# A change to a kernel

A Trainium2 kernel in Tile for eight cores. Each change is traced through the code before it is run; then its result is given, and at the end why.

## The inputs

From the reference program:

~~~python
D_MODEL = 1024
BATCH = 1
SEQ = 512
DEPTH = 1
HEAD_DIM = 64
A_HEADS = 8
A_KV_HEADS = 2
B_HEADS = 8
B_KV_HEADS = 2
WINDOW = 128
BLOCK = 128
GRID_W = 64
ROPE_THETA = 10000.0
N_EXPERTS = 32
TOP_K = 4
D_FF = 1024
MOE_BLOCK = 128
SWIGLU_LIMIT = 7.0
SWIGLU_ALPHA = 1.702
LN_EPS = 1e-5
RMS_EPS = 1e-6
NEG_INF = -1e30
DN_ALPHA = (2.0 * DEPTH) ** 0.25
DN_BETA = (8.0 * DEPTH) ** -0.25
A_Q = A_HEADS * HEAD_DIM
A_KV = A_KV_HEADS * HEAD_DIM
B_Q = B_HEADS * HEAD_DIM
B_KV = B_KV_HEADS * HEAD_DIM
IN_SPLITS = (A_Q, A_KV, A_KV, B_Q, B_KV, B_KV, D_MODEL, D_MODEL)
IN_WIDTH = sum(IN_SPLITS)
IN_OFFSETS = tuple(int(o) for o in np.cumsum(IN_SPLITS)[:-1])
ALIBI_SLOPES = tuple(2.0 ** (-8.0 * (h + 1) / A_HEADS) for h in range(A_HEADS))
kernel_name = "hybrid_window_grid_attn_moe_deepnorm"
~~~

The reference program's inputs, by name, type and shape, before any split over the cores:

~~~text
x: bfloat16 [1, 512, 1024]
ln0_g: bfloat16 [1024]
ln0_b: bfloat16 [1024]
w_in: bfloat16 [1, 1024, 3584]
a_sink: bfloat16 [1, 8]
b_q_norm: bfloat16 [1, 64]
b_k_norm: bfloat16 [1, 64]
w_branch_a: bfloat16 [1, 512, 1024]
w_branch_b: bfloat16 [1, 512, 1024]
w_out: bfloat16 [1, 1024, 1024]
ln1_g: bfloat16 [1, 1024]
ln1_b: bfloat16 [1, 1024]
w_router: bfloat16 [1, 1024, 32]
b_router: bfloat16 [1, 32]
w_gate: bfloat16 [1, 32, 1024, 1024]
b_gate: bfloat16 [1, 32, 1024]
w_up: bfloat16 [1, 32, 1024, 1024]
b_up: bfloat16 [1, 32, 1024]
w_down: bfloat16 [1, 32, 1024, 1024]
b_down: bfloat16 [1, 32, 1024]
ln2_g: bfloat16 [1, 1024]
ln2_b: bfloat16 [1, 1024]
~~~

## The kernel

This version passes the check below. Parts that the changes do not touch are left out, as marked.

~~~python
import numpy as np
import concourse.bass as bass
from concourse import mybir
F32 = mybir.dt.float32
BF = mybir.dt.bfloat16
ALU = mybir.AluOpType
ACTF = mybir.ActivationFunctionType
AX = mybir.AxisListType
CORES = ("core_a", "core_b", "hbm")
GROUP = [list(range(8))]
ALPHA = 2.0 ** 0.25
NEG = -1e30
CAP = 128
def input_shard_spec():
    e = (None, CORES, None, None)
    b = (None, CORES, None)
    return {"w_gate": e, "w_up": e, "w_down": e, "b_gate": b, "b_up": b}
def _tables():
    tok = np.arange(512)
    row, col = tok // 64, tok % 64
    inv = 10000.0 ** (-np.arange(16, dtype=np.float64) * (2.0 / 32))
    ang_r = (row[:, None] * inv[None, :]).reshape(4, 128, 16).transpose(1, 0, 2).reshape(128, 64)
    ang_c = (col[:, None] * inv[None, :])[:128]
    ang = np.concatenate([ang_r, ang_c], 1)
    f32 = np.concatenate([np.cos(ang), np.sin(ang)], 1).astype(np.float32)
    return f32, (2.0 ** -(np.arange(8) + 1.0)).astype(np.float32).reshape(1, 8)
def build(tc, ins, outs):
# ... lines 28 to 37 left out
    cst = es.enter_context(tc.tile_pool(name="cst", bufs=1))
    wpool = es.enter_context(tc.tile_pool(name="wp", bufs=13))
    es_p = ExitStack()
    ps = [es_p.enter_context(tc.tile_pool(name="psA", bufs=1, space=bass.MemoryType.PSUM))]
    nbufs = {"bank": 5, "sm": 2, "o": 1}
    def bank(shape, dt=F32, name="bank", tag="bank"):
        return ps[0].tile(shape, dt, name=name, tag=tag, bufs=nbufs[tag])
    def small(shape, dt=F32, name="small"):
        return bank(shape, dt, name, "sm")
    def unit(name):
        return [wpool.tile([128, 4, 1024], BF, name=f"{name}{i}", tag="unit") for i in range(2)]
# ... lines 49 to 52 left out
    pa1 = es_1.enter_context(tc.tile_pool(name="pa1", bufs=1))
    pa = es_a.enter_context(tc.tile_pool(name="pa", bufs=1))
    xt = pa1.tile([128, 4, 1024], BF, name="xt")
    wi = pa1.tile([128, 8, 640], BF, name="wi")
    x_nat = x.rearrange("(t p) d -> p t d", p=128)
    def wslice(dst0, off, n):
        nc.sync.dma_start(out=wi[:, :, dst0:dst0 + n], in_=w_in[:, :, bass.ds(off, n)])
    tf = cst.tile([128, f32t.shape[1]], F32, name="tf")
    tb = cst.tile([128, 640], BF, name="tb")
    ident, selr, ones, tri, iota = [tb[:, i * 128:(i + 1) * 128] for i in range(5)]
    nc.gpsimd.memset(ones, 1.0)
    nc.gpsimd.affine_select(out=ident, in_=ones, pattern=[[1, 128]], base=0, channel_multiplier=-1, compare_op=ALU.is_equal, fill=0.0)
    gbr = pa1.tile([16, 128], BF, name="gbr")
    gbr1 = pa1.tile([16, 128], BF, name="gbr1")
    grow = pa1.tile([1, 192], BF, name="grow")
# ... lines 68 to 85 left out
    biasA = cst.tile([128, 384], BF, name="biasA")
    nc.gpsimd.iota(biasA[:], pattern=[[-1, 384]], base=128, channel_multiplier=1, allow_small_or_imprecise_dtypes=True)
    nc.gpsimd.affine_select(out=selr[0:6, :], in_=ones[0:6, :], pattern=[[0, 128]], base=-4, channel_multiplier=1, compare_op=ALU.is_ge, fill=0.0)
    xo = cst.tile([128, 512], BF, name="xo")
    wr = cst.tile([128, 8, 32], BF, name="wr")
    brow = cst.tile([1, 32], BF, name="brow")
    bdn = cst.tile([32, 1024], BF, name="bdn")
    bgr = cst.tile([64, 128], BF, name="bgr")
    brows = cst.tile([128, 1024], BF, name="brows")
    nc.gpsimd.memset(brows[:], 0.0)
    nc.gpsimd.memset(brows[32:33, :], 1.0)
    vrow = cst.tile([8, 512], BF, name="vrow")
    vb = [cst.tile([128, 512], BF, name=nm_) for nm_ in ("g0b", "b0b", "g1b", "b1b", "g2b", "b2b")]
# ... lines 99 to 116 left out
    def stream(dst, src):
        d = nc.sync.dma_start(out=dst, in_=src)
        n_ = len(chain)
        depth = 8 if n_ < 18 else 4 if n_ < 76 else 6
        if len(chain) >= depth:
            tc.add_manual_dep(d.ins, chain[-depth].ins.name,
                              mybir.DependencyInfo(mybir.DependencyClass.Sync, mybir.DependencyReason.DATA),
                              reason="bounded backlog")
        chain.append(d)
        for _ in range(min(len(smalls), 1 if len(chain) % 5 else 2)):
            dst_, src_ = smalls.pop(0)
            nc.sync.dma_start(out=dst_, in_=src_)
    def stream_mat(dst, m):
        v = m.rearrange("(k p) n -> p k n", p=128)
        for k in range(8):
            stream(dst[k // 4][:, k % 4, :], v[:, k, :])
# ... lines 133 to 140 left out
    seltw = cst.tile([128, 256], BF, name="seltw")
    selt = seltw[:].rearrange("p (t m) -> p t m", t=4)
    hmf = cst.tile([128, 2, 64], F32, name="hmf")
    halfm = hmf[:].rearrange("p a b -> p (a b)")
    idf = cst.tile([128, 128], F32, name="idf")
    identf = idf[:]
    mhalf = cst.tile([128, 8], F32, name="mhalf")
    nc.vector.memset(mhalf[:], -0.5)
    def rsqrt(o, v, n):
        nc.gpsimd.tensor_tensor(out=o, in0=v, in1=mhalf[:, 0:n], op=ALU.pow)
    xT = pa.tile([128, 8, 512], BF, name="xT")
    st6 = pa1.tile([128, 4, 2, 6], F32, name="st6")
    mv = pa1.tile([128, 4, 2], F32, name="mv")
    gcf = cst.tile([128, 4, 8], F32, name="gcf")
    gb4 = cst.tile([128, 8, 4], BF, name="gb4")
    nat = pa.tile([128, 4, 6, 64], BF, name="nat")
    kA = pa.tile([128, 512], BF, name="kA")
    nc.gpsimd.memset(nat[:, :, 5, :], 0.0)
    nc.gpsimd.memset(kA[64:128, :], 0.0)
    warm = cst.tile([1, 8], F32, name="warm")
# ... lines 161 to 163 left out
    def warm_pe(n):
        for _ in range(n):
            tc.keep_in_program_order(nc.tensor.matmul(heat0[:], lhsT=ones, rhs=ones.unsqueeze(1).broadcast_to([128, 4, 128]), start=True, stop=True))
# ... lines 167 to 171 left out
        nc.scalar.copy(out=xT[:, :, t * 128:(t + 1) * 128], in_=tp[:])
# ... lines 173 to 182 left out
    gqk = pa1.tile([128, 2, 64], F32, name="gqk")
    nc.scalar.copy(out=gqk[:].rearrange("p a d -> p (a d)"), in_=gqs[:])
    for t in range(4):
        nc.vector.bn_aggr(out=mv[:, t, :], in_=st6[:, t, :, :])
    rstd = pa.tile([128, 4], F32, name="rstd")
    vep = pa1.tile([128, 4], F32, name="vep")
    sv = pa1.tile([128, 4, 3], F32, name="sv")
    nc.vector.tensor_scalar(out=vep[:], in0=mv[:, :, 1], scalar1=1e-5, scalar2=None, op0=ALU.add)
    nc.vector.tensor_scalar(out=sv[:, :, 0], in0=mv[:, :, 0], scalar1=-1.0, scalar2=None, op0=ALU.mult)
    wp_ = pa.tile([128, 8, 640], BF, name="wpr")
    wl = pa.tile([128, 8, 128], BF, name="wl")
# ... lines 194 to 198 left out
    st6r = pa1.tile([128, 4, 3, 2], BF, name="st6r")
# ... lines 200 to 203 left out
    shi = pa.tile([4, 640], BF, name="shi")
    slo = pa.tile([4, 640], BF, name="slo")
    def fold_act(c0, c1):
        for k in range(8):
            nc.scalar.activation(wp_[:, k, c0:c1], wi[:, k, c0:c1], ACTF.Copy, scale=gcf[:, 0, k:k + 1])
    def colsum(c0, c1):
        sA = small([4, 512], name="sA")
        n = c1 - c0
        for k in range(8):
            nc.tensor.matmul(sA[:, 0:n], lhsT=gb4[:, k, :], rhs=wi[:, k, c0:c1], start=(k == 0), stop=(k == 7))
        nc.scalar.copy(out=shi[:, c0:c1], in_=sA[:, 0:n])
        nc.vector.tensor_sub(out=slo[:, c0:c1], in0=sA[:, 0:n], in1=shi[:, c0:c1])
# ... lines 216 to 223 left out
    skc = cst.tile([128, 2], F32, name="skc")
    nc.vector.tensor_copy(out=skc[:], in_=skp[:])
    nsk = cst.tile([128, 2], F32, name="nsk")
# ... lines 227 to 233 left out
    rows = pa.tile([6, 512], BF, name="rows")
    nc.scalar.copy(out=rows[:], in_=rp[:])
# ... lines 236 to 241 left out
    cosG = pa.tile([128, 4, 2, 64], F32, name="cosG")
    sinG = pa.tile([128, 4, 2, 64], F32, name="sinG")
    gsw = pa1.tile([128, 2, 64], F32, name="gsw")
# ... lines 245 to 249 left out
        for tg, gsrc, dst in ((trig[0], gqk, cosG), (trig[1], gsw, sinG)):
# ... lines 251 to 262 left out
    nc.gpsimd.tensor_copy(out=identf, in_=ident)
    def spread(i, dst):
        bp = bank([128, 512], name="bp")
        for h in range(2):
            mm = (nc.tensor.matmul(bp[h * 64:(h + 1) * 64, :], lhsT=ident[0:8, 2 * i - 4 + h:2 * i - 3 + h].broadcast_to([8, 64]), rhs=vrow[:], start=True, stop=True))
            if i < 4:
                tc.keep_in_program_order(mm)
        nc.scalar.copy(out=dst[:], in_=bp[:])
    gps1 = small([128, 2, 8], BF, name="gps1")
    nc.tensor.transpose(gps1[:].rearrange("p a k -> p (a k)"), gbr1[:], ident[0:16, 0:16])
    nc.vector.tensor_copy(out=gcf[:, 2:4], in_=gps1[:])
    wrf = cst.tile([128, 8, 2, 32], F32, name="wrf")
    onesf = cst.tile([128, 128], F32, name="onesf")
    nc.gpsimd.memset(onesf[:], 1.0)
    epsr = cst.tile([1, 2, 2], F32, name="epsr")
# ... lines 278 to 280 left out
    for i in range(2):
        nc.gpsimd.tensor_mul(out=wrf[:, :, i, :], in0=wr[:], in1=gcf[:, 2 + i, :].unsqueeze(2).broadcast_to([128, 8, 32]))
    pa2 = es_a.enter_context(tc.tile_pool(name="pa2", bufs=1, reuse_waits="tile"))
    R = pa.tile([128, 512], F32, name="R")
    Rp = small([128, 512], name="Rp")
    nc.tensor.matmul(Rp[:], lhsT=selr[0:6, :], rhs=rows[:], start=True, stop=True)
    colsum(256, 384)
    vt = pa.tile([128, 4, 128], BF, name="vt")
    sq = pa.tile([128, 4, 2, 64], F32, name="sq")
    ms = pa.tile([128, 4, 2], F32, name="ms")
    fs = pa.tile([128, 4, 2], F32, name="fs")
    t1 = pa.tile([128, 4, 128], F32, name="t1")
    t2 = pa.tile([128, 4, 128], F32, name="t2")
    qk = pa.tile([128, 4, 2, 64], F32, name="qk", tag="sq")
    for hh in range(2):
        hs = slice(hh * 2, hh * 2 + 2)
        pq = pns[hh][:, :, 0:128]
        nc.scalar.activation(sq[:, hs].rearrange("p t q d -> p t (q d)"), pq, ACTF.Square)
        nc.vector.tensor_mul(out=t1[:, hs], in0=pq, in1=cosG[:, hs].rearrange("p t q d -> p t (q d)"))
        pqv = pq.rearrange("p t (b s j) -> p t b s j", s=2, j=16)
        sg = sinG[:, hs].rearrange("p t q (b s j) -> p t (q b) s j", s=2, j=16)
        t2v = t2[:, hs].rearrange("p t (b s j) -> p t b s j", s=2, j=16)
        for s in range(2):
            nc.vector.tensor_mul(out=t2v[:, :, :, s, :], in0=pqv[:, :, :, 1 - s, :], in1=sg[:, :, :, s, :])
        if hh == 0:
            nc.scalar.copy(out=R[:], in_=Rp[:])
    rsb = rstd[:].unsqueeze(2).broadcast_to([128, 4, 2])
    nc.vector.reduce_sum(out=ms[:], in_=sq[:], axis=AX.X)
    nc.vector.tensor_mul(out=ms[:], in0=ms[:], in1=rsb)
# ... lines 310 to 315 left out
    qkA = pa.tile([128, 512], BF, name="qkA")
    def colproj(c0):
        pt = bank([128, 512], name="pt")
        for k in range(8):
            nc.tensor.matmul(pt[:], lhsT=wp_[:, k, c0:c0 + 128], rhs=xT[:, k, :], start=(k == 0), stop=False)
        for sx in (shi, slo):
            nc.tensor.matmul(pt[:], lhsT=sx[:, c0:c0 + 128], rhs=rows[0:4, :], start=False, stop=(sx is slo))
        return pt
    pA = colproj(256)
    nc.vector.scalar_tensor_tensor(out=qkA[:], in0=pA[:], scalar=0.125, in1=R[:], op0=ALU.mult, op1=ALU.mult)
    nc.vector.tensor_mul(out=kA[0:64, :], in0=pA[64:128, :], in1=R[64:128, :])
    def stats(nm, me, nq, ei):
        pm = bank([128, 2], name="pm")
        pin = tc.keep_in_program_order if nm == "l1" else lambda i: i
        pin(nc.tensor.matmul(pm[:], lhsT=onesf[0:1, :], rhs=epsr[:, ei, :], start=True, stop=False))
        for q in range(nq):
            pin(nc.tensor.matmul(pm[:], lhsT=halfm, rhs=me[:, q, :], start=False, stop=(q == nq - 1)))
        nmu = cst.tile([128, 1], F32, name=nm + "nmu")
        var = cst.tile([128, 1], F32, name=nm + "var")
        rr = cst.tile([128, 1], F32, name=nm + "rr")
        nc.vector.tensor_scalar(out=nmu[:], in0=pm[:, 0:1], scalar1=-1.0, scalar2=None, op0=ALU.mult)
        nc.vector.scalar_tensor_tensor(out=var[:], in0=nmu[:], scalar=pm[:, 0:1], in1=pm[:, 1:2], op0=ALU.mult, op1=ALU.add)
        rsqrt(rr[:], var[:], 1)
        return nmu, rr
    me0 = cst.tile([128, 1, 2], F32, name="me0")
    xoj = cst.tile([128, 512], BF, name="xoj", tag="sqj2")
    xoq = cst.tile([128, 512], BF, name="xoq", tag="sqj")
# ... lines 343 to 345 left out
    h0a = cst.tile([128, 512], F32, name="h0a", tag="ha")
    nc.gpsimd.tensor_scalar(out=h0a[:], in0=xo[:], scalar1=nmu0[:, 0:1], scalar2=rr0[:, 0:1], op0=ALU.add, op1=ALU.mult)
    nc.gpsimd.affine_select(out=tri, in_=ones, pattern=[[1, 128]], base=0, channel_multiplier=-1, compare_op=ALU.is_gt, fill=0.0)
    nc.gpsimd.iota(iota, pattern=[[1, 128]], base=0, channel_multiplier=0, allow_small_or_imprecise_dtypes=True)
    nc.gpsimd.memset(seltw[:], 0.0)
    o_ps = bank([128, 512], name="o_ps", tag="o")
# ... lines 352 to 354 left out
    def span(kind, t):
        if kind == "B":
            return 0, 4
        return max(t - 1, 0), min(t + 2, 4)
    def scores(i):
# ... lines 360 to 362 left out
        if kind == "B":
            nc.tensor.matmul(sc[:], lhsT=qT[:, t * 128:(t + 1) * 128], rhs=kT[:], start=True, stop=False)
            nc.tensor.matmul(sc[:], lhsT=qlT[:, t * 128:(t + 1) * 128], rhs=kT[:], start=False, stop=True)
        else:
            n = (k1 - k0) * 128
            off = (k0 - (t - 1)) * 128
            nc.tensor.matmul(sc[:, 0:n], lhsT=qkA[:, t * 128:(t + 1) * 128], rhs=kA[:, k0 * 128:k1 * 128], start=True, stop=False)
            nc.tensor.matmul(sc[:, 0:n], lhsT=ident, rhs=biasA[:, off:off + n], start=False, stop=True)
        sc_of[i] = sc
    soft = {}
    def attend1(i):
# ... lines 374 to 376 left out
        nm = pa2.tile([128, 1], F32, name="nm", bufs=4)
        mx = pa2.tile([128, 1], F32, name="mx", bufs=4)
        nc.vector.reduce_max(out=mx[:], in_=sc[:, 0:n], axis=AX.X)
        if kind == "A":
            nc.vector.tensor_scalar(out=nm[:], in0=mx[:], scalar1=-1.0, scalar2=nsink, op0=ALU.mult, op1=ALU.min)
        else:
            nc.vector.tensor_scalar(out=nm[:], in0=mx[:], scalar1=-1.0, scalar2=None, op0=ALU.mult)
        pr = wsc[0][:, b3, :]
        sm = pa2.tile([128, 1], F32, name="sm", bufs=4)
        nc.scalar.activation(pr[:, 0:n], sc[:, 0:n], ACTF.Exp, bias=nm[:, 0:1], accum_out=sm[:, 0:1])
        if kind == "A":
            es_ = pa2.tile([128, 1], F32, name="es_", bufs=2)
            nc.scalar.activation(es_[:], sink, ACTF.Exp, bias=nm[:, 0:1])
        soft[i] = (pr, sm, es_ if kind == "A" else None)
    def attend2(i):
        kind, t = order[i]
        k0, k1 = span(kind, t)
        nk, n, b3 = k1 - k0, (k1 - k0) * 128, i % 3
        pr, sm, es_ = soft.pop(i)
        pn_ = wsc[0][:, 3 + b3, :]
        pS = wsc[0][:, 6 + b3, :].rearrange("p (j q) -> p j q", j=4)
        if kind == "A":
            nc.vector.tensor_add(out=sm[:], in0=sm[:], in1=es_[:])
        ri = pa2.tile([128, 1], F32, name="ri", bufs=4)
        nc.vector.reciprocal(out=ri[:], in_=sm[:])
        nc.vector.tensor_scalar(out=pn_[:, 0:n], in0=pr[:, 0:n], scalar1=ri[:, 0:1], scalar2=None, op0=ALU.mult)
        pT = small([128, 4, 128], BF, name="pT")
        for j in range(nk):
            nc.tensor.transpose(pT[:, j, :], pn_[:, j * 128:(j + 1) * 128], ident)
        nc.scalar.copy(out=pS[:, 0:nk, :], in_=pT[:, 0:nk, :])
        c0 = 0 if kind == "A" else 64
        for j in range(nk):
            nc.tensor.matmul(o_ps[c0:c0 + 64, t * 128:(t + 1) * 128], lhsT=vt[:, k0 + j, c0:c0 + 64], rhs=pS[:, j, :], start=(j == 0), stop=(j == nk - 1))
    scx = pa1.tile([128, 4, 1024], BF, name="scx", tag="xt")
    gat = scx[:, 0, :].rearrange("p (i f) -> p i f", i=2)
    grecv = scx[:, 1, :].rearrange("p (r i f) -> p r i f", r=8, i=2)
    def gate(i):
        pg = colproj(384 + 128 * i)
        gt = pa2.tile([128, 512], F32, name="gt", tag="gt", bufs=2)
        nc.vector.tensor_mul(out=gt[:], in0=pg[:], in1=R[:])
        return gt
    fold_act(384, 640)
# ... lines 419 to 421 left out
    wsc.append(pa1.tile([128, 10, 512], BF, name="wsc", tag="wi"))
    nc.vector.tensor_mul(out=fs[:], in0=fs[:], in1=rsb)
    nc.vector.tensor_scalar(out=fs[:, :, 0], in0=fs[:, :, 0], scalar1=0.125, scalar2=None, op0=ALU.mult)
    nc.vector.tensor_mul(out=qk[:].rearrange("p t q d -> p (t q) d"), in0=t1[:].rearrange("p t (q d) -> p (t q) d", q=2),
                         in1=fs[:].rearrange("p t q -> p (t q)").unsqueeze(2).broadcast_to([128, 8, 64]))
    nc.scalar.copy(out=nat[:, :, 0:2, :], in_=qk[:, :, 0, :].unsqueeze(2).broadcast_to([128, 4, 2, 64]))
    nc.scalar.copy(out=nat[:, :, 2, :], in_=qk[:, :, 1, :])
    nc.vector.tensor_sub(out=nat[:, :, 4, :], in0=qk[:, :, 0, :], in1=nat[:, :, 0, :])
    nc.vector.tensor_sub(out=nat[:, :, 3, :], in0=qk[:, :, 1, :], in1=nat[:, :, 2, :])
# ... lines 431 to 438 left out
    for i, (c, nm_) in enumerate(((0, "qT"), (2, "kT"), (4, "qlT"))):
        tq = tqA[:, i, :] if i < 2 else tqB[:]
        for t in range(4):
            nc.tensor.transpose(tq[:, t * 128:(t + 1) * 128], nat[:, t, c:c + 2, :].rearrange("p c d -> p (c d)"), ident)
        tl = pa.tile([128, 512], BF, name=nm_)
        (nc.scalar.copy if i != 1 else nc.vector.tensor_copy)(out=tl[:], in_=tq)
        qkT.append(tl)
    qT, kT, qlT = qkT
    gts.append(gate(1))
    attend1(2)
    attend2(1)
# ... lines 450 to 479 left out
    def add_stats(nm, dst, ops, ei):
        me = cst.tile([128, 2, 2], F32, name=nm + "me")
        sqj = cst.tile([128, 512], BF, name=nm + "sq", tag="sqj")
        for q in range(2):
            in0, sc_, in1 = ops(qs[q])
            nc.vector.scalar_tensor_tensor(out=dst[:, qs[q]], in0=in0, scalar=sc_, in1=in1, op0=ALU.mult, op1=ALU.add, accum_out=me[:, q, 0:1])
            nc.scalar.activation(sqj[:, qs[q]], dst[:, qs[q]], ACTF.Square, accum_out=me[:, q, 1:2])
        return me
    nc.gpsimd.tensor_mul(out=h0a[:], in0=h0a[:], in1=g0b[:])
    nc.gpsimd.tensor_add(out=h0a[:], in0=h0a[:], in1=b0b[:])
    heat0 = bank([128, 512], name="heat0")
    for i in range(6):
        tc.keep_in_program_order(nc.tensor.matmul(heat0[:], lhsT=ident, rhs=wb[0][:, 0, 0:512], start=True, stop=True))
    spread(2, g1b)
    spread(3, b1b)
    gvs = grecv.rearrange("p r i f -> p (r i) f")
    mer = scx[:, 3, 0:512].rearrange("p (n f) -> p n f", n=8)
    for a_, w_ in ((0, 4), (4, 2), (6, 2)):
# ... lines 498 to 504 left out
        m1 = pa2.tile([128, w_, 64], F32, name="m1", tag="m1", bufs=2)
        m2_ = pa2.tile([128, w_, 64], F32, name="m2_", tag="m2", bufs=2)
# ... lines 507 to 514 left out
    for k in range(8):
        tc.keep_in_program_order(nc.tensor.matmul(scp[:].rearrange("p i e -> p (i e)"), lhsT=onesf[:, 0:64], rhs=wrf[:, k].rearrange("p i e -> p (i e)"), start=(k == 0), stop=False))
    tc.keep_in_program_order(nc.tensor.matmul(scp[:, 1, :], lhsT=ones[0:1, 0:64], rhs=brow[:], start=False, stop=True))
    rsc = cst.tile([64, 2, 32], F32, name="rsc")
    pre = pa2.tile([128, 512], F32, name="pre")
# ... lines 520 to 524 left out
    hT = pa2.tile([128, 4, 128], F32, name="hT", tag="gt", bufs=2)
    nc.vector.tensor_copy(out=hT[:, 0:2], in_=ht[0][:])
    nc.scalar.copy(out=hT[:, 2:4], in_=ht[1][:])
    nc.scalar.copy(out=rsc[:], in_=scp[:])
    h1 = cst.tile([128, 512], F32, name="h1")
    h1b = cst.tile([128, 512], BF, name="h1b")
    nc.vector.scalar_tensor_tensor(out=h1[:], in0=pre[:], scalar=nmu1[:, 0:1], in1=g1b[:], op0=ALU.add, op1=ALU.mult)
    lg = bank([64, 32], name="lg")
    for j in range(4):
        for h in range(2):
            tc.keep_in_program_order(nc.tensor.matmul(lg[:], lhsT=hT[:, j, h * 64:(h + 1) * 64], rhs=wrf[:, h * 4 + j, 0, :], start=(h == 0 and j == 0), stop=(h == 1 and j == 3)))
    lgs = cst.tile([64, 32], F32, name="lgs")
    tc.keep_in_program_order(nc.vector.scalar_tensor_tensor(out=lgs[:], in0=rsc[:, 0, :], scalar=nmu1[0:64, 0:1], in1=lg[:], op0=ALU.mult, op1=ALU.add))
    tc.keep_in_program_order(nc.vector.scalar_tensor_tensor(out=lgs[:], in0=lgs[:], scalar=rr1[0:64, 0:1], in1=rsc[:, 1, :], op0=ALU.mult, op1=ALU.add))
    es_p.close()
    ps[0] = es.enter_context(tc.tile_pool(name="psB", bufs=1, space=bass.MemoryType.PSUM))
# ... lines 541 to 543 left out
    pb = es.enter_context(tc.tile_pool(name="pb", bufs=1, reuse_waits="tile"))
    xs = pb.tile([128, 4, 8, 128], BF, name="xs")
    h1all = pb.tile([128, 4, 1024], BF, name="h1all")
    cx = pb.tile([128, 4, 4], F32, name="cx")
    rsr = [pb.tile([128, 4, 512], BF, name=f"rsr{h}") for h in range(2)]
    top = cst.tile([64, 8], F32, name="top")
    tc.keep_in_program_order(nc.vector.max(out=top[:], in_=lgs[:]))
    ntop = cst.tile([64, 1], F32, name="ntop")
    tc.keep_in_program_order(nc.vector.tensor_scalar(out=ntop[:], in0=top[:, 0:1], scalar1=-1.0, scalar2=None, op0=ALU.mult))
    ex = cst.tile([64, 32], F32, name="ex")
    nc.scalar.activation(ex[:], lgs[:], ACTF.Exp, bias=ntop[:, 0:1])
    tc.keep_in_program_order(nc.vector.scalar_tensor_tensor(out=h1b[:], in0=h1[:], scalar=rr1[:, 0:1], in1=b1b[:], op0=ALU.mult, op1=ALU.add))
    exm = cst.tile([64, 32], F32, name="exm")
    esum = cst.tile([64, 1], F32, name="esum")
    nc.vector.scalar_tensor_tensor(out=exm[:], in0=lgs[:], scalar=top[:, 3:4], in1=ex[:], op0=ALU.is_ge, op1=ALU.mult, accum_out=esum[:, 0:1])
    nc.vector.reciprocal(out=esum[:], in_=esum[:])
    comb = cst.tile([64, 32], F32, name="comb")
    nc.vector.tensor_scalar(out=comb[:], in0=exm[:], scalar1=esum[:, 0:1], scalar2=None, op0=ALU.mult)
    with tc.collective(replica_groups=GROUP, shared_outs=[cx[:]], sems=1, stream="c") as cc:
        inc = cc.remote_dma_broadcast_einops(cx[:], comb[:], remote_sem=cc.sems[0], rearrange="R (t p) (S e) -> S (R p) t e", sizes={"p": 16})
        cc.wait_inc(cc.sems[0], inc, acquire=[cx[:]])
    for h in range(2):
        hs = slice(h * 512, (h + 1) * 512)
        with tc.collective(replica_groups=GROUP, shared_outs=[h1all[:, :, hs]], sems=1, stream=f"h{h}") as cc:
            inc = cc.remote_dma_broadcast_einops(h1all[:, :, hs], h1b[h * 64:(h + 1) * 64, :], remote_sem=cc.sems[0],
                                                 repeat="R (t p) f -> S (R p) t f", sizes={"p": 16})
            cc.wait_inc(cc.sems[0], inc, acquire=[h1all[:, :, hs]])
    ctp = bank([32, 64], name="ctp")
    nc.tensor.transpose(ctp[:], comb[:], identf[0:64, 0:64])
    ctb = cst.tile([32, 64], BF, name="ctb")
    nc.scalar.copy(out=ctb[:], in_=ctp[:])
    h1a = cst.tile([128, 512], F32, name="h1a", tag="ha")
    tc.keep_in_program_order(nc.vector.scalar_tensor_tensor(out=h1[:], in0=h1[:], scalar=rr1[:, 0:1], in1=b1b[:], op0=ALU.mult, op1=ALU.add))
    nc.scalar.mul(h1a[:], h1[:], ALPHA)
    gu = [[pb.tile([128, 8, 128], BF, name=f"gu{i}{b}") for b in range(2)] for i in range(2)]
    sgs = [pb.tile([128, 8, 128], BF, name=f"sg{b}") for b in range(2)]
    tc.keep_in_program_order(nc.scalar.activation(warm[:], mhalf[0:1, :], ACTF.Sigmoid))
    yTs = [pb.tile([128, 4, 128], BF, name=f"yT{h}") for h in range(2)]
# ... lines 582 to 587 left out
    s16 = pb.tile([128, 16], F32, name="s16")
    tc.keep_in_program_order(nc.vector.reduce_sum(out=s16[:], in_=ident.rearrange("p (b j) -> p j b", j=16), axis=AX.X))
    tc.keep_in_program_order(nc.vector.tensor_copy(out=seltw[:, 0:240].rearrange("p (t m) -> p t m", t=3)[:, :, 0:16], in_=s16[:].unsqueeze(1).broadcast_to([128, 3, 16])))
    tc.keep_in_program_order(nc.vector.tensor_copy(out=seltw[:, 240:256], in_=s16[:]))
    onehot = pb.tile([128, 4, 128], BF, name="onehot")
    tc.keep_in_program_order(nc.gpsimd.tensor_copy(out=onehot[:], in_=ident[:, 0:4].unsqueeze(2).broadcast_to([128, 4, 128])))
    tc.keep_in_program_order(nc.gpsimd.memset(onehot[32:33, :, :], 1.0))
    heat = bank([128, 512], name="heat")
    spread(4, g2b)
    spread(5, b2b)
    for i in range(4):
        nc.tensor.matmul(heat[:], lhsT=ident, rhs=g1b[:], start=True, stop=True)
    msk = pb.tile([128, 4, 4], BF, name="msk")
    nc.vector.tensor_scalar(out=msk[:], in0=cx[:], scalar1=0.0, scalar2=None, op0=ALU.is_gt)
    rk = bank([128, 20], name="rk")
    fl = lambda a: a.rearrange("p t e -> p (t e)")
    nc.tensor.matmul(rk[:, 0:16], lhsT=tri, rhs=fl(msk[:]), start=True, stop=False)
    for t in range(3):
        nc.tensor.matmul(rk[:, 4 * t + 4:16].rearrange("p (t e) -> p t e", e=4), lhsT=ones, rhs=msk[:, t, :].unsqueeze(1).broadcast_to([128, 3 - t, 4]), start=False, stop=(t == 2))
    for t in range(4):
        nc.tensor.matmul(rk[:, 16:20], lhsT=ones, rhs=msk[:, t, :], start=(t == 0), stop=(t == 3))
    for i in range(2):
        tc.keep_in_program_order(nc.tensor.matmul(heat[:], lhsT=tri, rhs=g1b[:], start=True, stop=True))
    cnt = pb.tile([1, 5], mybir.dt.int32, name="cnt")
    nc.vector.tensor_scalar(out=cnt[:, 0:4], in0=rk[0:1, 16:20], scalar1=1.0, scalar2=float(CAP), op0=ALU.max, op1=ALU.min)
    nc.vector.reduce_max(out=cnt[:, 4:5], in_=rk[0:1, 16:20], axis=AX.X)
    rnk = pb.tile([128, 4, 4], F32, name="rnk")
    bigm = pb.tile([128, 4, 4], F32, name="bigm")
# ... lines 616 to 618 left out
    sel = [pb.tile([128, 4, 128], BF, name=f"sel{t}") for t in range(4)]
    for e in range(4):
        for t in range(4):
            nc.vector.tensor_scalar(out=sel[t][:, e, :], in0=iota, scalar1=rnk[:, t, e:e + 1], scalar2=None, op0=ALU.is_equal)
    shp = {}
    lds, ns = nc.values_load_multi_w_load_instructions(cnt[0:1, 0:4], engines=[g.engine for g in engs], min_val=1, max_val=128,
        skip_runtime_bounds_check_because="the vector engine clamps the counts to [1, CAP] before the load")
    for eng in engs:
        for e in range(4):
            shp[eng, e] = eng.shape_register(e)
        pat = [[(1, ns[e])] if eng is nc.tensor else [(1, ns[e]), (128, 4)] for e in range(4)]
        eng.move_shape([shp[eng, e] for e in range(4)], pat)
    shp1 = [nc.vector.shape_register(4 + e) for e in range(4)]
# ... lines 632 to 634 left out
    cxh = pb.tile([128, 2, 4, 4], BF, name="cxh")
    cxb, cxl = cxh[:, 0], cxh[:, 1]
    nc.vector.tensor_copy(out=cxb, in_=cx[:])
    nc.vector.tensor_sub(out=cxl, in0=cx[:], in1=cxb)
    def gather(es_):
        for k4, e in [(a, b) for a in range(2) for b in es_]:
            px = bank([128, 4, 128], name="px")
            for k in range(4):
                kk = k4 * 4 + k
                for t in range(4):
                    nc.tensor.matmul(dyn(nc.tensor, e, px[:, k, :]), lhsT=h1all[:, t, kk * 128:(kk + 1) * 128], rhs=dyn(nc.tensor, e, sel[t][:, e, :]), start=(t == 0), stop=(t == 3))
            o_ = xs[:, e, k4 * 4:k4 * 4 + 4, :]
            if k4:
                nc.scalar.activation(dyn(nc.scalar, e, o_), dyn(nc.scalar, e, px[:]), ACTF.Copy)
            else:
                nc.vector.tensor_copy(out=dyn(nc.vector, e, o_), in_=dyn(nc.vector, e, px[:]))
    wsl = pb.tile([128, 4], F32, name="wsl")
    def slot_weights():
        wps = bank([128, 4, 2], name="wps")
        for e in range(4):
            for t in range(4):
                nc.tensor.matmul(wps[:, e, :], lhsT=sel[t][:, e, :], rhs=cxh[:, :, t, e], start=(t == 0), stop=(t == 3))
        nc.vector.reduce_sum(out=wsl[:], in_=wps[:], axis=AX.X)
    selT = pb.tile([128, 4, 4, 128], BF, name="selT")
    bgf = cst.tile([128, 2, 4, 8], F32, name="bgf")
    bgp = bank([128, 64], BF, name="bgp")
    nc.tensor.transpose(bgp[:], bgr[:], ident[0:64, 0:64])
    nc.vector.tensor_copy(out=bgf[:].rearrange("p i e f -> p (i e f)"), in_=bgp[:])
    ys = pb.tile([128, 4, 1024], BF, name="ys")
    part = pb.tile([128, 4, 1024], BF, name="part", tag="xs")
    pacc = pb.tile([128, 4, 1024], BF, name="pacc")
    acts, downs = {}, {}
    def load_gu(e):
        wg, wu = unit(f"wg{e}"), unit(f"wu{e}")
        stream_mat(wg, ins["w_gate"][0, e])
        stream_mat(wu, ins["w_up"][0, e])
        return wg, wu
    def load_d(e):
        wd = unit(f"wd{e}")
        v = ins["w_down"][0, e].rearrange("(k p) n -> p k n", p=128)
        if e < 3:
            stream_mat(wd, ins["w_down"][0, e])
            downs[e] = lambda f, h: wd[f // 4][:, f % 4, h * 512:(h + 1) * 512]
        else:
            hv = [w_[:].rearrange("p k n -> p (k n)").rearrange("p (f n) -> p f n", f=8) for w_ in wd]
            for h in range(2):
                for q in range(4):
                    stream(hv[h][:, 2 * q:2 * q + 2, :], v[:, 2 * q:2 * q + 2, h * 512:(h + 1) * 512])
            downs[e] = lambda f, h: hv[h][:, f, :]
    dv1 = lambda e, ap: ap.shape_from_register(shp1[e])
    def proj(e, i, w_, f4):
        pg = bank([128, 4, 128], name="pg")
        for f in range(4):
            ff = f4 * 4 + f
            fs_ = slice(ff * 128, (ff + 1) * 128)
            if i:
                nc.tensor.matmul(dyn(nc.tensor, e, pg[:, f, :]), lhsT=brows[:, fs_], rhs=dyn(nc.tensor, e, onehot[:, e, :]), start=True, stop=False)
            for k in range(8):
                nc.tensor.matmul(dyn(nc.tensor, e, pg[:, f, :]), lhsT=w_[k // 4][:, k % 4, fs_],
                                 rhs=dyn(nc.tensor, e, xs[:, e, k, :]), start=(i == 0 and k == 0), stop=(k == 7))
        return pg
    def gate(e, wg):
        g2, sg = gu[0][e % 2], sgs[e % 2]
        for f4 in range(2):
            fs_ = slice(f4 * 4, f4 * 4 + 4)
            pg = proj(e, 0, wg, f4)
            for f in range(4):
                ff = f4 * 4 + f
                nc.vector.tensor_scalar(out=dv1(e, g2[:, ff, :]), in0=dv1(e, pg[:, f, :]), scalar1=bgf[:, 0, e, ff:ff + 1], scalar2=7.0, op0=ALU.add, op1=ALU.min)
            nc.scalar.activation(dyn(nc.scalar, e, sg[:, fs_]), dyn(nc.scalar, e, g2[:, fs_]), ACTF.Sigmoid, scale=1.702)
        for f4 in range(2):
            fs_ = slice(f4 * 4, f4 * 4 + 4)
            nc.vector.tensor_mul(out=sg[:, fs_], in0=sg[:, fs_], in1=g2[:, fs_])
        acts[e] = sg
    def up(e, wu):
        uc, sg = gu[1][e % 2], acts[e]
        at = pb.tile([128, 8, 128], BF, name="at", bufs=2)
        for f4 in range(2):
            fs_ = slice(f4 * 4, f4 * 4 + 4)
            pg = proj(e, 1, wu, f4)
            nc.vector.tensor_scalar(out=dyn(nc.vector, e, uc[:, fs_]), in0=dyn(nc.vector, e, pg[:]), scalar1=8.0, scalar2=-6.0, op0=ALU.min, op1=ALU.max)
            nc.vector.tensor_mul(out=at[:, fs_], in0=uc[:, fs_], in1=sg[:, fs_])
        acts[e] = at
    def gate_up(e):
        wg, wu = load_gu(e)
        gate(e, wg)
        up(e, wu)
    def down(e, h, py, fs_):
        for f in fs_:
            tc.keep_in_program_order(nc.tensor.matmul(py[:], lhsT=acts[e][:, f, :], rhs=downs[e](f, h), start=(f == 0), stop=(f == 7)))
        if 7 in fs_:
            nc.scalar.activation(ys[:, e, h * 512:(h + 1) * 512], py[:], ACTF.Identity, scale=wsl[:, e:e + 1])
    def down_t(e, h):
        pyT = bank([128, 4, 128], name="pyT")
        for nb in range(4):
            for f in range(8):
                nc.tensor.matmul(dyn(nc.tensor, e, pyT[:, nb, :]), lhsT=downs[e](f, h)[:, nb * 128:(nb + 1) * 128],
                                 rhs=dyn(nc.tensor, e, acts[e][:, f, :]), start=(f == 0), stop=(f == 7))
        if h:
            nc.scalar.activation(dyn(nc.scalar, e, yTs[h][:]), dyn(nc.scalar, e, pyT[:]), ACTF.Copy)
        else:
            nc.vector.tensor_copy(out=dyn(nc.vector, e, yTs[h][:]), in_=dyn(nc.vector, e, pyT[:]))
    def turn(e, h):
        py = bank([128, 4, 128], BF, name="py")
        for nb in range(4):
            nc.tensor.transpose(py[:, nb, :], yTs[h][:, nb, :], ident)
        nc.scalar.activation(ys[:, e, h * 512:(h + 1) * 512], py[:].rearrange("p a b -> p (a b)"), ACTF.Identity, scale=wsl[:, e:e + 1])
    def transp(e):
        pt_ = bank([128, 4, 128], BF, name="pt_")
        for t in range(4):
            nc.tensor.transpose(pt_[:, t, :], sel[t][:, e, :], ident)
        nc.scalar.copy(out=selT[:, e], in_=pt_[:])
    def combine(es_, h, dst, prev):
        hs = slice(h * 512, (h + 1) * 512)
        pos = [bank([128, 512], name=f"po{t}") for t in range(4)]
        for e in es_:
            for t in range(4):
                first = e == es_[0]
                if prev is not None and t % 2:
                    nc.tensor.matmul(pos[t][:], lhsT=ident, rhs=prev[:, t, hs], start=True, stop=False)
                    first = False
                mm = nc.tensor.matmul(pos[t][:], lhsT=selT[:, e, t, :], rhs=ys[:, e, hs], start=first, stop=(e == es_[-1]))
                if prev is not None:
                    tc.keep_in_program_order(mm)
        for t in range(4):
            po = pos[t]
            if t % 2:
                nc.scalar.copy(out=dst[:, t, hs], in_=po[:])
            elif prev is None:
                nc.vector.tensor_copy(out=dst[:, t, hs], in_=po[:])
            else:
                nc.vector.tensor_add(out=dst[:, t, hs], in0=po[:], in1=prev[:, t, hs])
    gather((0, 1))
    gate_up(0)
    slot_weights()
    gather((2, 3))
    gate_up(1)
    load_d(0)
    for h in range(2):
        down_t(0, h)
    wg2, wu2 = load_gu(2)
    gate(2, wg2)
    for h in range(2):
        turn(0, h)
    for e in range(4):
        transp(e)
    load_d(1)
    up(2, wu2)
    for h in range(2):
        down_t(1, h)
    load_d(2)
    wg3, wu3 = load_gu(3)
    load_d(3)
    for h in range(2):
        turn(1, h)
        down_t(2, h)
    turn(2, 0)
    combine((0, 1, 2), 0, pacc, None)
    turn(2, 1)
    gate(3, wg3)
    combine((0, 1, 2), 1, pacc, None)
    up(3, wu3)
    py3 = [bank([128, 512], name=f"py3{h}") for h in range(2)]
    down(3, 0, py3[0], range(8))
    ovf = unit("ovf")[0]
    xc = gu[0][0]
    sc_sel, sc_selT = gu[1][0][:, 0:4, :], gu[1][0][:, 4:8, :]
    wdb = ovf[:, 0, :]
    wgb, wub = [ovf[:, i, :].rearrange("p (k n) -> p k n", k=8) for i in (1, 2)]
    yc = ovf[:, 3, :]
    tmp = pb.tile([128, 8, 128], BF, name="tmp", tag="at", bufs=2)
    rsh = pb.tile([128, 4], F32, name="rsh")
    ycf = pb.tile([128, 1024], F32, name="ycf", tag="fin")
    wsc1 = pb.tile([128, 1], F32, name="wsc1")
    cwe = pb.tile([128, 2, 4], BF, name="cwe")
    bge = pb.tile([128, 2, 8], F32, name="bge")
    with tc.If(top_cnt > CAP):
        with tc.For_i(0, 4, 1) as e:
            one = bass.ds(e, 1)
            nc.vector.tensor_copy(out=rsh[:].unsqueeze(2), in_=rnk[:, :, one])
            nc.vector.tensor_copy(out=cwe[:, 0].unsqueeze(2), in_=cxb[:, :, one])
            nc.vector.tensor_copy(out=cwe[:, 1].unsqueeze(2), in_=cxl[:, :, one])
            nc.vector.tensor_copy(out=bge[:].unsqueeze(2), in_=bgf[:, :, one, :])
            with tc.For_i(0, (top_cnt - 1) // CAP, 1):
                nc.vector.tensor_scalar(out=rsh[:], in0=rsh[:], scalar1=-float(CAP), scalar2=None, op0=ALU.add)
                for t in range(4):
                    nc.vector.tensor_scalar(out=sc_sel[:, t, :], in0=iota, scalar1=rsh[:, t:t + 1], scalar2=None, op0=ALU.is_equal)
                wp1 = bank([128, 1], name="wp1")
                for t in range(4):
                    nc.tensor.matmul(wp1[:], lhsT=sc_sel[:, t, :], rhs=cwe[:, 0, t:t + 1], start=(t == 0), stop=False)
                    nc.tensor.matmul(wp1[:], lhsT=sc_sel[:, t, :], rhs=cwe[:, 1, t:t + 1], start=False, stop=(t == 3))
                nc.vector.tensor_copy(out=wsc1[:], in_=wp1[:])
                with tc.For_i(0, 8, 1) as k:
                    px = bank([128, 128], name="px")
                    for t in range(4):
                        nc.tensor.matmul(px[:], lhsT=h1all[:, t, bass.ds(k * 128, 128)], rhs=sc_sel[:, t, :], start=(t == 0), stop=(t == 3))
                    nc.vector.tensor_copy(out=xc[:, bass.ds(k, 1), :], in_=px[:].unsqueeze(1))
                pt_ = bank([128, 4, 128], BF, name="pt_")
                for t in range(4):
                    nc.tensor.transpose(pt_[:, t, :], sc_sel[:, t, :], ident)
                nc.scalar.copy(out=sc_selT, in_=pt_[:])
                nc.vector.memset(ycf[:], 0.0)
                with tc.For_i(0, 8, 1) as f:
                    fs_ = bass.ds(f * 128, 128)
                    nc.gpsimd.dma_start(out=wgb, in_=ins["w_gate"][0, one].rearrange("o (k p) n -> p (o k) n", p=128)[:, :, fs_])
                    nc.gpsimd.dma_start(out=wub, in_=ins["w_up"][0, one].rearrange("o (k p) n -> p (o k) n", p=128)[:, :, fs_])
                    nc.gpsimd.dma_start(out=wdb, in_=ins["w_down"][0, one].rearrange("o p n -> (o p) n")[fs_, :])
                    pg = bank([128, 2, 128], name="pg")
                    for i, w_ in enumerate((wgb, wub)):
                        for k in range(8):
                            nc.tensor.matmul(pg[:, i, :], lhsT=w_[:, k, :], rhs=xc[:, k, :], start=(k == 0), stop=(k == 7))
                        nc.vector.tensor_scalar(out=tmp[:, i, :], in0=pg[:, i, :], scalar1=bge[:, i, bass.ds(f, 1)], scalar2=7.0, op0=ALU.add, op1=ALU.min)
                    nc.scalar.activation(tmp[:, 2, :], tmp[:, 0, :], ACTF.Sigmoid, scale=1.702)
                    nc.vector.tensor_scalar(out=tmp[:, 1, :], in0=tmp[:, 1, :], scalar1=-7.0, scalar2=1.0, op0=ALU.max, op1=ALU.add)
                    nc.vector.tensor_mul(out=tmp[:, 2, :], in0=tmp[:, 2, :], in1=tmp[:, 0, :])
                    nc.vector.tensor_mul(out=tmp[:, 3, :], in0=tmp[:, 1, :], in1=tmp[:, 2, :])
                    for h in range(2):
                        hs = slice(h * 512, (h + 1) * 512)
                        py = bank([128, 512], name="py")
                        nc.tensor.matmul(py[:], lhsT=tmp[:, 3, :], rhs=wdb[:, hs], start=True, stop=True)
                        nc.vector.tensor_add(out=ycf[:, hs], in0=py[:], in1=ycf[:, hs])
                nc.scalar.activation(yc, ycf[:], ACTF.Identity, scale=wsc1[:, 0:1])
                with tc.For_i(0, 4, 1) as t:
                    for h in range(2):
                        hs = slice(h * 512, (h + 1) * 512)
                        po = bank([128, 512], name="po")
                        nc.tensor.matmul(po[:], lhsT=sc_selT[:, bass.ds(t, 1), :].rearrange("p o m -> p (o m)"), rhs=yc[:, hs], start=True, stop=True)
                        pv = pacc[:, bass.ds(t, 1), hs].rearrange("p o m -> p (o m)")
                        nc.vector.tensor_add(out=pv, in0=po[:], in1=pv)
    down(3, 1, py3[1], range(8))
    def reduce_scatter(h, c0, c1):
        dst = rsr[h][:, :, c0:c1]
        with tc.collective(replica_groups=GROUP, shared_outs=[dst], sems=1, stream=f"r{h}{c0}") as cc:
            inc = cc.remote_dma_broadcast_einops(dst, part[:, :, h * 512 + c0:h * 512 + c1], remote_sem=cc.sems[0],
                                                 rearrange="R (S p) t f -> S (R p) t f", sizes={"p": 16})
            cc.wait_inc(cc.sems[0], inc, acquire=[dst])
    for h in range(2):
        combine((3,), h, part, pacc)
        step = 256 if h else 512
        for c in range(0, 512, step):
            reduce_scatter(h, c, c + step)
    acc = [bank([128, 256], name=f"acc{q}") for q in range(2)]
    for h in range(2):
        hs = slice(h * 64, (h + 1) * 64)
        for q in range(2):
            cs = slice(q * 256, (q + 1) * 256)
            nc.tensor.matmul(acc[q][hs, :], lhsT=ctb[:], rhs=bdn[:, h * 512 + q * 256:h * 512 + (q + 1) * 256], start=True, stop=False)
            for t in range(4):
                nc.tensor.matmul(acc[q][hs, :], lhsT=selt[:, t, :], rhs=rsr[h][:, t, cs], start=False, stop=(t == 3))
    fin = pb.tile([128, 1024], F32, name="fin", tag="fin")[:, 0:512]
    me2 = add_stats("l2", fin, lambda c: (acc[c.start // 256][:], 1.0, h1a[:, c]), 0)
    nmu2, rr2 = stats("l2", me2, 2, 0)
    fo = pb.tile([128, 512], BF, name="fo")
# ... lines 888 to 890 left out
    ev = pb.tile([128, 8, 512], BF, name="ev", tag="h1all")
# ... lines 892 to 897 left out
    for q in range(2):
        for h in range(2):
            (nc.sync if h else nc.scalar).dma_start(out=ov[:, :, h * 512 + q * 256:h * 512 + (q + 1) * 256], in_=ev[h * 64:(h + 1) * 64, :, q * 256:(q + 1) * 256])
    es.close()
def kernel(tc, ins, outs):
    build(tc, ins, outs)
~~~

## The check

Each version is built for the chip and then run in the instruction-level simulator with its race detector on. The run must end, and the outputs must be finite and agree with the reference within bounds. A version can fail by a data race, a semaphore race, a deadlock, NaN or inf, wrong values, a read of memory that it has not written, or a refusal by the build. The simulator fills memory that was never written with NaN and refuses most reads of bytes that still belong to an earlier tile. Tile gives a tile its slot at its first write; tiles of one tag take their slots in the order in which the code first writes them, while other ready work may be reordered; a deadlock over slots is found when the kernel is built.

## Change 1, to the kernel above

~~~diff
--- before.py
+++ after.py
@@ -663,6 +663,8 @@
     ys = pb.tile([128, 4, 1024], BF, name="ys")
     part = pb.tile([128, 4, 1024], BF, name="part", tag="xs")
     pacc = pb.tile([128, 4, 1024], BF, name="pacc")
+    for t in (1, 3):
+        nc.gpsimd.memset(pacc[:, t, :], 0.0)
     acts, downs = {}, {}
     def load_gu(e):
         wg, wu = unit(f"wg{e}"), unit(f"wu{e}")
@@ -744,22 +746,23 @@
         for t in range(4):
             nc.tensor.transpose(pt_[:, t, :], sel[t][:, e, :], ident)
         nc.scalar.copy(out=selT[:, e], in_=pt_[:])
+    odd = {}
     def combine(es_, h, dst, prev):
         hs = slice(h * 512, (h + 1) * 512)
-        pos = [bank([128, 512], name=f"po{t}") for t in range(4)]
+        pos = [odd[h, t] if (h, t) in odd else bank([128, 512], name=f"po{t}") for t in range(4)]
         for e in es_:
             for t in range(4):
-                first = e == es_[0]
-                if prev is not None and t % 2:
-                    nc.tensor.matmul(pos[t][:], lhsT=ident, rhs=prev[:, t, hs], start=True, stop=False)
-                    first = False
-                mm = nc.tensor.matmul(pos[t][:], lhsT=selT[:, e, t, :], rhs=ys[:, e, hs], start=first, stop=(e == es_[-1]))
+                keep = t % 2 and prev is None
+                mm = nc.tensor.matmul(pos[t][:], lhsT=selT[:, e, t, :], rhs=ys[:, e, hs], start=(e == es_[0] and (h, t) not in odd), stop=(e == es_[-1] and not keep))
                 if prev is not None:
                     tc.keep_in_program_order(mm)
         for t in range(4):
             po = pos[t]
             if t % 2:
-                nc.scalar.copy(out=dst[:, t, hs], in_=po[:])
+                if prev is None:
+                    odd[h, t] = po
+                else:
+                    nc.scalar.copy(out=dst[:, t, hs], in_=po[:])
             elif prev is None:
                 nc.vector.tensor_copy(out=dst[:, t, hs], in_=po[:])
             else:
@@ -794,7 +797,7 @@
     gate(3, wg3)
     combine((0, 1, 2), 1, pacc, None)
     up(3, wu3)
-    py3 = [bank([128, 512], name=f"py3{h}") for h in range(2)]
+    py3 = [bank([128, 512], name="py30")]
     down(3, 0, py3[0], range(8))
     ovf = unit("ovf")[0]
     xc = gu[0][0]
@@ -861,6 +864,10 @@
                         nc.tensor.matmul(po[:], lhsT=sc_selT[:, bass.ds(t, 1), :].rearrange("p o m -> p (o m)"), rhs=yc[:, hs], start=True, stop=True)
                         pv = pacc[:, bass.ds(t, 1), hs].rearrange("p o m -> p (o m)")
                         nc.vector.tensor_add(out=pv, in0=po[:], in1=pv)
+        for h in range(2):
+            for t in (1, 3):
+                nc.tensor.matmul(odd[h, t][:], lhsT=ident, rhs=pacc[:, t, h * 512:(h + 1) * 512], start=False, stop=False)
+    py3.append(bank([128, 512], name="py31"))
     down(3, 1, py3[1], range(8))
     def reduce_scatter(h, c0, c1):
         dst = rsr[h][:, :, c0:c1]
~~~

### Trace

1. The hunks in order.
 - Hunk 1: two `nc.gpsimd.memset(pacc[:, t, :], 0.0)`, t = 1 and 3, on SBUF tile `pacc` (pool `pb`, own tag, one slot).
 - Hunk 2: dictionary `odd`; `combine` reuses `odd[h, t]` as PSUM tile when present; the `ident` × `prev` matmul is removed; start and stop flags change; odd t are no longer copied to `dst` when `prev is None`.
 - Hunk 3: `py3` holds one tile, `py30`.
 - Hunk 4: inside `tc.If`, after `For_i(0, 4, 1) as e`, four matmuls add `pacc[:, t, ...]` into `odd[h, t]`; `py31` is created after the If. All PSUM tiles in the hunks have tag `bank`.

2. Memset legality and first writer. `pacc` is bf16 in SBUF, the slice is [128, 1024], and GpSimd may write SBUF. Before, odd t of `pacc` were written by `nc.scalar.copy(out=dst[:, t, hs], ...)`, h = 0 then h = 1. Now that copy runs only for `prev` given, with dst `part`. Who writes `pacc[:, 1]` and `pacc[:, 3]` before a read? The memsets, both halves (0:1024). Even t come from `nc.vector.tensor_copy(out=dst[:, t, hs], in_=po[:])`, both h. So all four rows of `pacc` are written before the If body's `in1=pv`. No unwritten bytes there.

3. Does the earlier first write of `pacc` land on a live tile? Its slot belongs to `pb` and is not shared by tag. Bytes underneath may have belonged to earlier pools; `reuse_waits="tile"` is set on `pb`, and every printed use of the attention tiles precedes this line in code. A write at this point depends only on older work. Can it wedge the GpSimd queue? The memset waits on nothing that a later GpSimd instruction produces. This closes.

4. Flags in the first combine, `es_ = (0, 1, 2)`, h = 0, `prev is None`.
 - t = 1, e = 0: `(0, 1) not in odd`, so start = True; `keep` true, stop = False.
 - e = 1: start False. e = 2: start False, stop False.
 - then `odd[0, 1] = po`, with no read.
 - t = 0: start True at e = 0, `keep` is 0, stop True at e = 2, copied out.
 The insertion into `odd` comes after the matmul loop, so no flag is disturbed. h = 1 has keys (1, 1), (1, 3), not yet present, so the same flags result.

5. Flags in the final combine, `es_ = (3,)`, `prev = pacc`. h = 0, t = 1: `pos[1]` is `odd[0, 1]`; start = `True and False` = False; `keep` = False, stop = True. So the product of expert 3 adds to the sum of 0, 1, 2. t = 0: start True on a fresh bank, then `tensor_add(out=dst..., in0=po[:], in1=prev[:, t, hs])`. One PSUM input, one SBUF input: legal. Odd t: `nc.scalar.copy` to `part`. Every row of `part` for this half is written. h = 1 repeats it with `odd[1, 1]` and `odd[1, 3]`.

6. Do the accumulate bits survive between steps 4 and 5? The Trainium skill's page on PSUM says that a `first_mm` clears bits over the whole 2 KiB bank on the quadrants written and only that bank, and that `last_mm` has no effect. Each `odd` tile is [128, 512] fp32 = 2,048 bytes, a whole bank. Other start=True matmuls (`pg`, `py`, `wp1`, `po`) use other live tiles, hence other banks. The first matmul has M = 128 and N = 512, so all bits are set in the bank. A later start=False adds everywhere. ScalarE and VectorE writes do not touch the bits, and none writes an `odd` tile. This closes.

7. Values with the If not taken. Odd rows: `odd` = experts 0..2 + expert 3, in fp32, without the earlier bf16 rounding through `pacc`. The zero in `pacc` odd rows is simply not used. Even rows are as before. The final sum equals the old sum up to rounding.

8. Values with the If taken. The overflow loop runs `pv = pacc[:, bass.ds(t, 1), hs]...; tensor_add(out=pv, in0=po[:], in1=pv)` for t = 0..3. For t = 1 it starts from 0 and ends at the overflow alone, over e = 0..3 and every batch. The new matmuls are at the indentation of the `with tc.For_i(0, 4, 1) as e` line, so they run once, after all e. Were they inside the e loop, partial overflow would be added repeatedly; the indentation rules that out. Even t carry base + overflow as before. No double count.

9. Operands of the new matmuls: lhsT `ident` [128, 128] bf16, rhs `pacc[:, t, h*512:(h+1)*512]` [128, 512] bf16, out [128, 512] fp32. N = 512 fills one bank, within the limit. Contents of `ident` are intact: `selt` and `onehot` only read it. rhs was written by VectorE in the loop and by GpSimd in the memset; Tile tracks both and adds the waits, with the loop's back edge a full barrier besides.

10. PSUM slots. Is there room for four held banks? The lines after `ps[0] = ... "psB"` are left out, so the new `nbufs["bank"]` is unseen. The original dictionary sums to 5 + 2 + 1 = 8 banks, and after that point printed code only uses tag `bank`. Walk with eight:
 - combine h = 0: four live, two kept.
 - `turn(2, 1)`: 2 + 1. `gate(3)`: 2 + up to 2.
 - combine h = 1: 2 + 4 = 6, four kept afterwards.
 - `up(3)`: 4 + up to 2. `py30`: 4 + 1, released by the `activation` of `down`.
 - If body: 4 kept; `wp1`, `px`, `pt_`, `pg`, `py`, `po` each read soon after being written, so code order needs 4 + 2 (`pg` with another).
 - `py31`: 5. Final combine h = 0: 4 + two new (even t) = 6; afterwards two kept.
 - h = 1: 2 + two new. `acc`: two.
 The peak demand in code order is 6.

11. Can the held tiles block in another way? A strictly rotating allocator would come back to the kept slot; but slots come from a free pool at first write, so later tiles take the other four. First writes go in code order, and every later tile's release needs only work that precedes it or its own reader. `combine` for expert 3 waits on `ys[:, 3]`, made by `down(3, 0)` and `down(3, 1)`, which need one further bank each; that bank is free with four held. No cycle.

12. `py31` moved. Who uses `py3[1]`? Only `down(3, 1, py3[1], range(8))`, after the append. `py3[0]` has its user before the If. Its list index 1 exists by then. In the overflow body `py3` is not named. Closes.

13. Order and races on `odd`. The e = 0..2 matmuls are unpinned, but write one tile, so same-tile dependencies hold their order, and the Trainium skill's page on TensorE states that MATMULs start and complete in program order. The reader of `odd` is only the last ScalarE copy, after the final matmul, and Tile serializes two engines on a bank. The removed matmuls were the only PE reads of `prev`; no explicit wait accompanied them.

14. Weighing. No fault is found. The riskiest access is the start=False accumulation into `odd[h, t]` after long unrelated PE work; it is closed by `start=(e == es_[0] and (h, t) not in odd)` with whole-bank tiles that stay allocated until `nc.scalar.copy`. The remaining doubt is the unseen bank count: fewer than six would deadlock. The forecast is that the version passes.

Verdict before the run: it passes the check (chance of passing: 80 in 100).

### Result

The version deadlocked.

~~~text
concourse.bass_interp.DeadlockException: Deadlock detected!
Tile wp1_2505 (needed by I-2452, BassTileLoopBlock from kernel.py::815) is waiting for a slot of tag 'bank' of pool 'psB' (bufs=8); only 4 of that tag's slots are held (by po1_2235, po1_2337, po3_2237, po3_2339), but this control-flow block can't start until as many are free as its body uses.
If the tiles on a line above must be live at the same time, raise bufs= for their tag or give some of them another tag.
Core 0 deadlocked waiting for tile slot wp1_2505 (space=PSUM, bytes=262144, tag=Some("bank_psB_1039")) in instruction I-2452
Core 0, ins I-2603, InstMatmult from kernel.py::869 deadlocked waiting for instruction I-2602, InstTensorTensor from kernel.py::866 to complete in instruction I-2603
Core 0, ins I-2603, InstMatmult from kernel.py::869 deadlocked waiting for instruction I-2599, InstTensorTensor from kernel.py::866 to complete in instruction I-2603
~~~

## Trying a fix

The message says that the loop block at line 815, `with tc.For_i(0, 4, 1) as e`, cannot start: tag `bank` of `psB` has 8 slots, and 4 are held by `po1` and `po3` of the two first combines, kept in `odd` until after the If. As the message puts it, this loop block can't start until as many slots are free as its body uses. The body makes eight `bank` tiles: `wp1`, `px`, `pt_`, `pg`, two `py`, two `po`. Step 10 counted what is live at once, 4 + 2, and not the body's whole demand. The assignment `odd[h, t] = po` set it off. The waits of lines 866 and 869 only follow from it. A repair must bring the body to at most four slots, since PSUM has no ninth bank. Three tiles made before the If, like `ycf` and `tmp`, do so and keep the sums in PSUM.

~~~diff
--- before.py
+++ after.py
@@ -812,4 +812,7 @@
     cwe = pb.tile([128, 2, 4], BF, name="cwe")
     bge = pb.tile([128, 2, 8], F32, name="bge")
+    py = bank([128, 512], name="pyo")
+    pg = bank([128, 2, 128], name="pgo")
+    pt_ = bank([128, 4, 128], BF, name="pto")
     with tc.If(top_cnt > CAP):
         with tc.For_i(0, 4, 1) as e:
@@ -823,15 +826,12 @@
                 for t in range(4):
                     nc.vector.tensor_scalar(out=sc_sel[:, t, :], in0=iota, scalar1=rsh[:, t:t + 1], scalar2=None, op0=ALU.is_equal)
-                wp1 = bank([128, 1], name="wp1")
                 for t in range(4):
-                    nc.tensor.matmul(wp1[:], lhsT=sc_sel[:, t, :], rhs=cwe[:, 0, t:t + 1], start=(t == 0), stop=False)
-                    nc.tensor.matmul(wp1[:], lhsT=sc_sel[:, t, :], rhs=cwe[:, 1, t:t + 1], start=False, stop=(t == 3))
-                nc.vector.tensor_copy(out=wsc1[:], in_=wp1[:])
+                    nc.tensor.matmul(py[:, 0:1], lhsT=sc_sel[:, t, :], rhs=cwe[:, 0, t:t + 1], start=(t == 0), stop=False)
+                    nc.tensor.matmul(py[:, 0:1], lhsT=sc_sel[:, t, :], rhs=cwe[:, 1, t:t + 1], start=False, stop=(t == 3))
+                nc.vector.tensor_copy(out=wsc1[:], in_=py[:, 0:1])
                 with tc.For_i(0, 8, 1) as k:
-                    px = bank([128, 128], name="px")
                     for t in range(4):
-                        nc.tensor.matmul(px[:], lhsT=h1all[:, t, bass.ds(k * 128, 128)], rhs=sc_sel[:, t, :], start=(t == 0), stop=(t == 3))
-                    nc.vector.tensor_copy(out=xc[:, bass.ds(k, 1), :], in_=px[:].unsqueeze(1))
-                pt_ = bank([128, 4, 128], BF, name="pt_")
+                        nc.tensor.matmul(py[:, 0:128], lhsT=h1all[:, t, bass.ds(k * 128, 128)], rhs=sc_sel[:, t, :], start=(t == 0), stop=(t == 3))
+                    nc.vector.tensor_copy(out=xc[:, bass.ds(k, 1), :], in_=py[:, 0:128].unsqueeze(1))
                 for t in range(4):
                     nc.tensor.transpose(pt_[:, t, :], sc_sel[:, t, :], ident)
@@ -843,5 +843,4 @@
                     nc.gpsimd.dma_start(out=wub, in_=ins["w_up"][0, one].rearrange("o (k p) n -> p (o k) n", p=128)[:, :, fs_])
                     nc.gpsimd.dma_start(out=wdb, in_=ins["w_down"][0, one].rearrange("o p n -> (o p) n")[fs_, :])
-                    pg = bank([128, 2, 128], name="pg")
                     for i, w_ in enumerate((wgb, wub)):
                         for k in range(8):
@@ -854,5 +853,4 @@
                     for h in range(2):
                         hs = slice(h * 512, (h + 1) * 512)
-                        py = bank([128, 512], name="py")
                         nc.tensor.matmul(py[:], lhsT=tmp[:, 3, :], rhs=wdb[:, hs], start=True, stop=True)
                         nc.vector.tensor_add(out=ycf[:, hs], in0=py[:], in1=ycf[:, hs])
@@ -861,5 +859,5 @@
                     for h in range(2):
                         hs = slice(h * 512, (h + 1) * 512)
-                        po = bank([128, 512], name="po")
+                        po = py
                         nc.tensor.matmul(po[:], lhsT=sc_selT[:, bass.ds(t, 1), :].rearrange("p o m -> p (o m)"), rhs=yc[:, hs], start=True, stop=True)
                         pv = pacc[:, bass.ds(t, 1), hs].rearrange("p o m -> p (o m)")
~~~

Four held banks plus `pyo`, `pgo` and `pto` make seven; even with `py30` unreleased the total is eight. Each reuse of `py` starts a fresh group with start=True after the preceding read, so Tile's waits on the tile keep the values right, and the loops' back edges are barriers. The new risk is a PSUM tile made outside and first written inside the If, a form printed so far only for SBUF tiles. A fault after the If could also have been hidden. Chance of passing: 82 in 100.

The patched version passed the check.

The run confirms that three tiles made before the `If` remove the slot deadlock; it does not show whether the overflow body ran, and the patched version was not run on a chip. For the check the patch cures the fault. It gives up overlap: `py` now serves four uses, so the second half's matmul waits for the first half's read. "A repair must bring the body to at most four slots" is too strong: holding fewer `odd` tiles would also free slots, at the cost of part of the change.

## Why change 1 failed

The rule that decides the case is the message's own: a loop block can't start until as many slots are free as its body uses, and tiles held across it lower what is free. The message prints no count for the body. Before the change `nc.scalar.copy` emptied the odd tiles in each `combine` before the `If`, so they held nothing across it.

On a chip. The build stops while the instructions are being ordered, so no program exists and nothing reaches a chip.

The trace in hindsight. Step 10 went wrong: "each read soon after being written, so code order needs 4 + 2". It counted tiles live at one moment, as for straight-line code, and did not check how many slots a loop block needs free before it starts. Counting the `bank(` calls under `For_i(0, 4, 1) as e`, with those under `for h in range(2)` doubled, would have shown the risk.

Step 11's "No cycle" inherits the error: it considered later tiles one at a time, never the block's entry against a holder released only after it. Step 14's "fewer than six would deadlock" takes six slots as enough, which is also false, since eight were too few.

The accounts of flags and values in steps 4 to 9 are not contradicted: the patched version keeps the lines they describe and alters only the PSUM tiles that the overflow body uses.

To carry over. When a change keeps PSUM tiles alive across a Tile `If` or `For_i`, for a safe count add the held tiles to every tile of that tag that the block's body uses, and compare the sum with the slots; the peak of live tiles in code order can be too low.
